# A change to a kernel

A Trainium2 kernel in raw Bass. Each change is traced through the code before it is run; then its result is given, and at the end why.

## The inputs

From the reference program:

~~~python
D_MODEL = 1024
BATCH = 1
SEQ = 512
DEPTH = 2
BRANCH_W = D_MODEL // 2
N_BRANCHES = 3
POOL_WINDOWS = (2, 4, 8, 16)
POOL_GROUPS = 4
POOL_GROUP_W = BRANCH_W // POOL_GROUPS
RET_HEADS = 4
RET_HEAD_DIM = BRANCH_W // RET_HEADS
RET_CHUNK = 128
ROPE_BASE = 10000.0
RWKV_HEAD_DIM = 64
RWKV_HEADS = BRANCH_W // RWKV_HEAD_DIM
RWKV_W_LORA = 64
RWKV_A_LORA = 64
RWKV_SHIFT_W = 3 * BRANCH_W + RWKV_W_LORA + RWKV_A_LORA
IN_SPLIT_SIZES = (BRANCH_W, BRANCH_W, BRANCH_W, BRANCH_W, BRANCH_W, BRANCH_W,
                  RWKV_SHIFT_W, BRANCH_W, N_BRANCHES * D_MODEL)
D_IN = sum(IN_SPLIT_SIZES)
NORM_EPS = 1e-6
RET_NORM_EPS = 1e-5
RWKV_NORM_EPS = 64e-5
D_MIX = D_MODEL
HEAD_DIM = 64
D_SC = D_MIX // 4
D_ATT = D_MIX // 2
D_CC = D_MIX // 4
N_Q_HEADS = D_ATT // HEAD_DIM
N_KV_HEADS = 2
GQA_GROUP = N_Q_HEADS // N_KV_HEADS
SC_WIDTH = 3
CC_WIDTH = 31
WINDOW = 128
BLOCK = 128
ROPE_THETA = 10000.0
D_FF = 2816
LN_EPS = 1e-5
ALPHA = (2.0 * DEPTH) ** 0.25
def setup_inputs(seed=0):
    out = dict(first_inputs(seed))
    for name, value in second_inputs(seed + 1).items():
        if name != "x":
            out[name + "_2"] = value
    return out
def setup_inputs(seed=0):
    import zlib
    import numpy as np
    out = dict(_drawn_inputs(seed))
    spreads = {}
    factors = {'b_ada': 4.332,
     'pool_scale': 3.501,
     'ret_norm_g': 6.714,
     'rwkv_w2': 7.247,
     'rwkv_a0': 7.234,
     'rwkv_k_k': 4.161,
     'rwkv_k_a': 4.036,
     'rwkv_ln_w': 6.194,
     'rwkv_ln_b': 40.415,
     'attn_sink_2': 8.0,
     'cc_conv_b_2': 8.0,
     'cc_ln_g_2': 8.0,
     'cc_ln_b_2': 8.0}
    for name, (base, spread) in spreads.items():
        noise = np.random.default_rng([zlib.crc32(name.encode()), seed]).standard_normal(out[name].shape)
        drawn = base * np.exp(spread * noise) if base else spread * noise
        out[name] = __import__('jax').numpy.asarray(drawn.astype(out[name].dtype))
    for name, factor in factors.items():
        out[name] = (out[name] * factor).astype(out[name].dtype)
    return out
~~~

## The kernel

This version passes the check below. Parts that the changes do not touch are left out, as marked.

~~~python
from contextlib import ExitStack
import itertools
import numpy as np
import concourse.bass as bass
from concourse import mybir
F32 = mybir.dt.float32
FR = mybir.dt.float32r
I32 = mybir.dt.int32
U32 = mybir.dt.uint32
ALU = mybir.AluOpType
ACT = mybir.ActivationFunctionType
AX = mybir.AxisListType
# ... lines 13 to 65 left out
def constants():
# ... lines 67 to 75 left out
    out["misc"] = np.stack([fr[p % 64], sign], 1).astype(np.float32)
# ... lines 77 to 94 left out
    out["reset"] = np.broadcast_to((i % 128 != 0).astype(np.float32), (128, 512)).copy()
    cnt = np.stack([1.0 / np.minimum(i[:16] + 1, w) for w in POOLW]).reshape(-1)
    out["invcnt"] = np.broadcast_to(cnt.astype(np.float32), (128, 64)).copy()
# ... lines 98 to 100 left out
    both = np.stack([np.cos(ang[:64]), np.sin(ang[:64]) * sg[:64]])
# ... lines 102 to 132 left out
        assert key not in self.new, key
# ... lines 134 to 175 left out
class Kernel:
# ... lines 177 to 194 left out
    def col(self, key, j=0):
        c = self.colspec.at[key] + j
        return self.cols[:, c:c + 1]
    def bank(self, key):
        return self.banks[self.bank_of[key]]
# ... lines 200 to 207 left out
    def memory(self):
# ... lines 209 to 220 left out
        self.misc = a("misc", 2)
# ... lines 222 to 232 left out
        self.tmp = [a(f"tmp{i}", 512) for i in range(2)]
# ... lines 234 to 260 left out
        self.qr, self.kr, self.sw = b("qr", 512, c=cw), b("kr", 512, c=cw), b("sw", 512, c=cw)
        self.onat, self.sgr = self.sw, b("sgr", 512, c=cw)
        self.cosr, self.sinr = b("cosr", 512, c=cw), b("sinr", 512, c=cw)
# ... lines 264 to 315 left out
class Lane:
# ... lines 317 to 324 left out
    def up(self, *keys):
        self.n += 1
        for key in keys:
            self.k.marks.put(key, self.name, self.n)
        return self.k.sem(self.name), 1
# ... lines 330 to 335 left out
    def wait_ge(self, *keys):
        if self.serial:
            self.reach(self.name, self.n)
        for key in keys:
            self.reach(*self.k.marks.of(key))
# ... lines 341 to 344 left out
    def load(self, dst, src, key):
        sem = self.k.sem("ld_" + "_".join(map(str, key)))
        self.k.marks.put(key, "ld_" + "_".join(map(str, key)), 16)
        return self.e.dma_start(dst, src).then_inc(sem, 16)
# ... lines 349 to 379 left out
    def steps(self, n=8, mid=None):
        i = self.take()
        for s in range(n):
            if self.paced and s in self.at_steps and self.room():
                self.one()
            if s == n - 1:
                self.spend(i)
            yield
            if mid and s == n // 2 - 1:
                mid()
    def along(self, *ops):
        ops = itertools.chain(*ops)
        for _ in self.steps():
            next(ops, None)
            yield
        drain(ops)
    def now(self, n=8):
        drain(self.steps(n))
# ... lines 398 to 424 left out
ENGINES = ("pe", "dve", "act", "pool")
ALL = lambda name: tuple((name, e) for e in ENGINES)
class TensorE(Lane):
# ... lines 428 to 437 left out
    def bank(self, rota, key):
        slot = rota.take()
        if slot in self.k.slots:
            self.wait_ge(("free", self.k.slots[slot]))
        self.k.slots[slot] = key
        self.k.bank_of[key] = slot
        return self.k.banks[slot]
# ... lines 445 to 483 left out
        for key, p in zip(keys, pieces):
# ... lines 485 to 549 left out
        bank = self.bank(self.ps, ("xT", d))
# ... lines 551 to 586 left out
    def rows(self, l):
        k = self.k
        for i in range(4):
            bank = self.bank(self.ps, ("row", l, i))
            self.wait_ge(("dg", l, i), ("ones",))
            self.e.matmul(bank[:, :], k.ones[:, :], k.tmp[i % 2][:, :], start=True, stop=True).then_inc(*self.up(("row", l, i)))
# ... lines 593 to 595 left out
    def layer_a(self, l, nxt):
# ... lines 597 to 608 left out
        self.at(("ch", l))
# ... lines 610 to 619 left out
    def gate_unit(self, l, n, m):
        yield from self.proj(l, ("bg", l, n, m), 5248 + n * 1024 + m * 128, self.side3 if n else self.pool3)
    def pool(self, l):
        k = self.k
        for g in range(5):
            if 0 < g < 4:
                yield from self.proj(l, ("pu", l, g), g * 128, self.pool3)
            elif g:
                yield from self.gate_unit(l, 0, 0)
# ... lines 629 to 636 left out
    def branch(self, l, n, gates):
# ... lines 638 to 642 left out
        for m2 in range(4):
            for m in (2 * m2, 2 * m2 + 1):
                if m >= gates:
                    yield from self.gate_unit(l, n, m)
            yield from self.gemm([("by", l, n, 2 * m2 + i) for i in range(2)], "w_branch", (l, n), 256 * m2, oh, ol,
                                 lambda d: (("oh", l, n, d), ("ol", l, n, d)), rota, nk=4, by_k=n == 2 and m2 == 0)
    def last_gates(self, l):
        for m in range(8):
            yield from self.gate_unit(l, 2, m)
# ... lines 652 to 670 left out
    def retention(self, l):
        k = self.k
        for h in range(5):
            if h < 4:
                yield from self.proj(l, ("rqk", l, h, 0), 1024 + h * 128, self.side3)
            else:
                yield from self.gate_unit(l, 1, 0)
            if h:
                self.retain(l, h - 1)
            if h < 4:
                yield from self.proj(l, ("rqk", l, h, 1), 1536 + h * 128, self.side3)
            else:
                yield from self.gate_unit(l, 1, 1)
# ... lines 684 to 691 left out
            if h < 4:
                for j in range(4):
                    bank = self.bank(self.side3, ("rs", l, h, j))
                    self.wait_ge(("rot", l, h, 0), ("rot", l, h, 1))
# ... lines 696 to 702 left out
        bank = self.bank(self.side3, ("ro", l, h))
# ... lines 704 to 746 left out
        bank = self.bank(self.small3, key)
# ... lines 748 to 764 left out
        both = lambda p, q: k.AR[q:q + 64, p * 1024:(p + 1) * 1024].rearrange("p (two n) -> p two n", two=2)[:, :, cs]
# ... lines 766 to 773 left out
        bank = self.bank(self.ps, ("ct", at))
# ... lines 775 to 822 left out
        bank = self.bank(self.ps, ("cy", at, 5))
# ... lines 824 to 829 left out
        bank = self.bank(self.ps, ("cW", at))
# ... lines 831 to 838 left out
        bank = self.bank(self.ps, ("cw", at, 5))
# ... lines 840 to 846 left out
        bank = self.bank(self.ps, ("cS", at))
# ... lines 848 to 865 left out
        bank = self.bank(self.ps, ("cY", at))
# ... lines 867 to 886 left out
        bank = self.bank(self.ps, ("cT", (l, c, g)))
# ... lines 888 to 994 left out
        bank = self.bank(self.ps, ("qt", l, t))
# ... lines 996 to 999 left out
        bank = self.bank(self.ps, ("kt", l, a))
# ... lines 1001 to 1014 left out
        bank = self.bank(self.norm1, ("cm", l))
# ... lines 1016 to 1020 left out
        bank = self.bank(self.norm1, ("cv", l))
# ... lines 1022 to 1041 left out
        bank = self.bank(self.rows_rota, ("aot", l, nb))
# ... lines 1043 to 1082 left out
class VectorE(Lane):
    at_steps = (2, 6)
    norm_steps = (54, 60, 63, 64, 66, 71)
    def tt(self, o, a, b, op):
        return self.e.tensor_tensor(o, a, b, op)
    def ts(self, o, a, s1, s2, op0, op1=None):
        return self.e.tensor_scalar(o, a, s1, s2, op0) if op1 is None else self.e.tensor_scalar(o, a, s1, s2, op0, op1)
# ... lines 1090 to 1099 left out
    def program(self):
# ... lines 1101 to 1112 left out
        for t in range(4):
            self.wait_ge(("xr", ("A", 0), t))
            self.ts(k.xs[:, t * 1024:(t + 1) * 1024], k.x_tile(t), k.stat[:, 4 + t:5 + t], None, ALU.mult).then_inc(
# ... lines 1116 to 1122 left out
    def complements(self):
        k = self.k
        for l in range(DEPTH):
            for to, name, n in ((0, "mu_r", 13), (13, "k_a", 4)):
                c = k.colspec.at[(name, l)]
                self.ts(k.less[l][:, to:to + n], k.cols[:, c:c + n], -1.0, 1.0, ALU.mult, ALU.add).then_inc(*self.up(("less", l, to)))
    def angles(self):
# ... lines 1130 to 1134 left out
        self.wait_ge(("misc",))
        self.ts(pos, pos, k.misc[:, 0:1], None, ALU.mult).then_inc(*self.up())
# ... lines 1137 to 1142 left out
        for i, off in enumerate((0.25, 0.0)):
            ang = (k.cosr, k.sinr)[i][:, :]
            self.wait_ge()
            self.ts(turns, pos, float(1 / (2 * np.pi)), off, ALU.mult, ALU.add).then_inc(*self.up())
            yield
            self.wait_ge()
            self.ts(turns, turns, big, None, ALU.add).then_inc(*self.up())
            self.wait_ge()
            self.ts(turns, turns, big, None, ALU.subtract).then_inc(*self.up())
# ... lines 1152 to 1162 left out
            self.ts(ang, ang, float(off * 2 * np.pi), pi, ALU.add, ALU.min).then_inc(*self.up())
            self.wait_ge()
            self.ts(ang, ang, -pi, None, ALU.max).then_inc(*self.up(("ang", i)))
# ... lines 1166 to 1211 left out
    def rows(self, l):
        k = self.k
        for i in range(4):
            c = 16 + 4 * i if i < 2 else 4 * i - 8
            self.wait_ge(("ident",), *([("row", l, i - 2)] if i > 1 else []))
            self.tt(V4(k.tmp[i % 2]), k.ident[:, :].unsqueeze(1).broadcast_to([128, 4, 128]),
# ... lines 1218 to 1226 left out
    def layer_a(self, l, nxt):
# ... lines 1228 to 1238 left out
        self.at(("ch", l))
# ... lines 1240 to 1262 left out
    def gate_unit(self, l, n, m):
        yield from self.steps()
    def pool(self, l):
# ... lines 1266 to 1268 left out
        for g in range(5):
            if g:
                yield from self.steps()
            if g:
                self.wait_ge(("pd", l, g - 1))
                self.stt(sg, k.bank(("pd", l, g - 1))[:, :], k.col(("pool_scale", l), g - 1), sg, ALU.mult, ALU.mult).then_inc(
                    *self.up(("pm", l, g - 1), ("free", ("pd", l, g - 1))))
                self.lower(HALF(k.ol, g - 1), sg, HALF(k.oh, g - 1), [("oh", l, 0, g - 1)], [("ol", l, 0, g - 1)])
            if g == 4:
                break
            src, n, i, w = u, 1, 0, POOLW[g]
            while n < w:
                dst = s[i]
                self.wait_ge(("puc", l, g))
                self.tt(dst[:, n:512], src[:, n:512], src[:, 0:512 - n], ALU.add).then_inc(*self.up())
                self.wait_ge()
                self.e.tensor_copy(dst[:, 0:n], src[:, 0:n]).then_inc(*self.up())
                src, n, i = dst, 2 * n, 1 - i
            dd = s[i]
            self.wait_ge(("wcnt",), *([("pd", l, g - 1)] if g else []))
            self.stt(dd, src, 1.0 / w, u, ALU.mult, ALU.subtract).then_inc(*self.up())
            self.wait_ge()
            self.tt(dd[:, 0:16], src[:, 0:16], k.wcnt[:, g * 16:(g + 1) * 16], ALU.mult).then_inc(*self.up())
            self.wait_ge()
            self.tt(dd[:, 0:16], dd[:, 0:16], u[:, 0:16], ALU.subtract).then_inc(*self.up(("pdd", l, g)))
            if g:
                yield from self.steps()
            self.wait_ge(("pzs", l, g))
            self.tt(sg, k.bank(("pz", l, g))[:, :], sg, ALU.mult).then_inc(*self.up(("free", ("pz", l, g))))
    def branch(self, l, n, gates):
        left = ()
        for m2 in range(4):
            for m in (2 * m2, 2 * m2 + 1):
                if m >= gates:
                    yield from self.along(left)
                    left = ()
            pair = self.out_pair(l, 3) if n == 2 and m2 == 0 else iter(())
            next(pair, None)
            yield from self.along(pair)
            left = self.gated(l, n, m2)
            if n != 1:
                drain(left)
        self.left = left
        if n == 2:
            k = self.k
            self.lower(HALF(k.ml, 7), HALF(k.mrg, 7), HALF(k.mh, 7), [("mh", l, 7)], [("ml", l, 7)])
    def gated(self, l, n, m2):
        k = self.k
        for m in (2 * m2, 2 * m2 + 1):
            s = HALF(k.sg2, m) if n == 2 else k.tmp[m % 2][:, :]
            acc = HALF(k.mrg, m)
            y = ("by", l, n, m)
            self.wait_ge(y, ("bs", l, n, m))
            self.tt(acc if n == 0 else s, s, k.bank(y)[:, :], ALU.mult).then_inc(
                *self.up(("free", y), *([("bt", l, n, m)] if n == 0 else [])))
            yield
            if n:
                self.wait_ge()
                self.tt(acc, acc, s, ALU.add).then_inc(*self.up(("bt", l, n, m)))
                yield
            if n == 2 and m:
                self.lower(HALF(k.ml, m - 1), HALF(k.mrg, m - 1), HALF(k.mh, m - 1), [("mh", l, m - 1)], [("ml", l, m - 1)])
    def last_gates(self, l):
        for m in range(8):
            yield from self.steps()
    def out_part(self, l):
        for p in range(4):
            yield from self.along(self.out_pair(l, p - 1) if p else self.left)
    def out_pair(self, l, p):
        k = self.k
        y, z, key = HALF(k.KH, p), HALF(k.ogs, p), ("og", l, p)
        self.wait_ge(("ogs", l, p))
        self.tt(z, z, k.bank(key)[:, :], ALU.mult).then_inc(*self.up(("free", key)))
        yield
        self.wait_ge(("cyo", (l, 3, p // 2)))
        self.tt(y, y, z, ALU.mult).then_inc(*self.up(("oy", l, p)))
        for _ in range(4):
            yield
        self.lower(HALF(k.ol, p), y, HALF(k.oh, p), [("oh", l, 2, p)], [("ol", l, 2, p)])
    def rope(self, l, h, j):
        k = self.k
        dst = (k.qr, k.kr)[j][:, :]
        sw = k.tmp[j][:, :]
        key = ("rqk", l, h, j)
        bank = k.bank(key)
        self.wait_ge(key, *((("rot", l, 0), ("rot", l, 1)) if l else (("sin", 0),)), *ALL(("ch", l)),
# ... lines 1355 to 1363 stand in the diff
        yield
    def retained(self, l):
        k = self.k
        for _ in range(4):
            yield from self.steps()
        self.vs = self.decayed(l)
        next(self.vs)
    def decayed(self, l):
        k = self.k
        for t in range(4):
            key = ("rv", l, t)
            self.wait_ge(key, ("gam",), *ALL(("ch", l)))
            self.tt(V4(HALF(k.vret, t)), V4(k.bank(key)), k.gam[:, 4 * t:4 * t + 4].unsqueeze(2).broadcast_to([128, 4, 128]),
                    ALU.mult).then_inc(*self.up(("rvv", l, t), ("free", key)))
            yield
    def retention(self, l):
        k = self.k
# ... lines 1381 to 1387 stand in the diff
            if h:
                yield from self.along(self.spread(l, h - 1), itertools.islice(q, 1), self.level(l, h - 1), q)
            else:
                yield from self.along(q)
            if h == 4:
                drain(self.finish(l, 3))
            if h < 4:
                yield from self.along(self.finish_and_rope(l, h))
                self.wait_ge(("rgs", l, h))
                self.tt(k.sgr[:, :], k.bank(("rg", l, h))[:, :], k.sgr[:, :], ALU.mult).then_inc(
                    *self.up(("rgz", l, h), ("free", ("rg", l, h))))
                for j in range(4):
                    self.wait_ge(("rs", l, h, j), ("gmask",), *([("ro", l, h - 1)] if h else []))
                    self.tt(k.pt[:, TRI[j]:TRI[j] + 128], k.bank(("rs", l, h, j))[:, 0:128], k.gmask[:, 128:256],
                            ALU.mult).then_inc(*self.up(("rp", l, h, j), *([("free", ("rs", l, h, 3))] if j == 3 else [])))
                    yield
            yield
        self.at(("rd", l))
    def finish(self, l, h):
        k = self.k
        self.wait_ge(("rt", l, h))
        self.stt(k.sgr[:, :], k.bank(("rt", l, h))[:, :], k.col(("ret_g", l), h), k.sgr[:, :], ALU.mult,
                 ALU.mult).then_inc(*self.up(("ry", l, h), ("free", ("rt", l, h))))
        yield
        self.lower(HALF(k.ol, h), k.sgr[:, :], HALF(k.oh, h), [("oh", l, 1, h)], [("ol", l, 1, h)])
        yield
    def finish_and_rope(self, l, h):
        turn = self.rope(l, h, 1)
# ... lines 1416 to 1422 stand in the diff
        yield from turn
    def spread(self, l, h):
        st, ob = self.k.stat, self.k.bank(("ro", l, h))
        for i in range(4):
            self.wait_ge(("ro", l, h))
            self.e.bn_stats(st[:, 16 + 6 * i:22 + 6 * i], ob[:, i * 128:(i + 1) * 128]).then_inc(*self.up())
        yield
        for i in range(4):
            self.wait_ge()
            self.e.bn_aggr(st[:, 2 * i:2 * i + 2], st[:, 16 + 6 * i:22 + 6 * i]).then_inc(
                *self.up(*([("rst", l, h)] if i == 3 else [])))
        yield
    def level(self, l, h):
        k = self.k
        st, ob = k.stat, k.bank(("ro", l, h))
        for i in range(4):
            self.wait_ge(("rr", l, h), *([("rt", l, h - 1)] if h else []))
            self.ts(k.onat[:, i * 128:(i + 1) * 128], ob[:, i * 128:(i + 1) * 128], st[:, 2 * i:2 * i + 1],
                    st[:, 8 + i:9 + i], ALU.subtract, ALU.mult).then_inc(
                *self.up(*([("rn", l, h), ("free", ("ro", l, h))] if i == 3 else [])))
            if i % 2:
                yield
    def shifted(self, key, mu, out, done):
        k = self.k
        self.wait_ge(("ppc", key))
        self.stt(out, k.bank(key)[:, :], mu, k.PP[:, 0:512], ALU.mult, ALU.add).then_inc(*self.up(("pp", key), ("free", key), *done))
    def rwkv(self, l):
        k = self.k
        RT = [x[:, :] for x in k.RT]
        self.shifted(("wa", l), k.less[l][:, 12:13], k.wa[:, :], [("wam", l)])
        yield
        for p in range(4):
            mu = lambda n: k.col((n, l), p)
            sg, cum = RT[0], RT[1]
            self.wait_ge(("wsg", l, p), ("reset", l))
            self.e.tensor_tensor_scan(cum, k.reset[:, :], sg, 0.0, ALU.mult, ALU.add).then_inc(*self.up())
            c4 = cum.rearrange("p (c n) -> p c n", c=4)
            e4 = k.em[:, 16 * p:16 * p + 16]
            self.wait_ge()
            self.e.tensor_copy(e4[:, 12:16], c4[:, :, 63]).then_inc(*self.up())
            self.wait_ge()
            self.tt(e4[:, 8:12], c4[:, :, 127], e4[:, 12:16], ALU.subtract).then_inc(*self.up())
            self.wait_ge()
            self.e.tensor_copy(e4[:, 4:8], c4[:, :, 127]).then_inc(*self.up())
            self.wait_ge()
            self.tt(c4, c4, e4[:, 12:16].unsqueeze(2).broadcast_to([128, 4, 128]), ALU.subtract).then_inc(*self.up())
            self.wait_ge()
            self.tt(sg, cum, sg, ALU.subtract).then_inc(*self.up(("wcum", l, p)))
            E1, E2, E3 = RT[2], RT[1], RT[0]
            r = RT[3]
            self.shifted(("wr", l, p), k.less[l][:, p:p + 1], r, [])
            AR = k.AR[:, p * 1024:(p + 1) * 1024]
            self.wait_ge(("wE", l, p))
            self.tt(AR[:, 512:1024], r, E1, ALU.mult).then_inc(*self.up())
            if p:
                self.now()
            if p and not l:
                next(self.spare, None)
            yield
            self.now()
            if p and not l:
                next(self.spare, None)
            if p:
                yield
            kt = RT[4]
            self.shifted(("wk", l, p), k.less[l][:, 4 + p:5 + p], kt, [])
            a = RT[5]
            kk, q, am = RT[7], RT[6], RT[2]
            self.wait_ge()
            self.ts(kk, kt, mu("k_k"), None, ALU.mult).then_inc(*self.up(("wkk", l, p)))
            if not p:
                yield
            self.now()
            self.wait_ge(("wq", l, p))
            self.ts(k.nq[:, :], k.bank(("wq", l, p))[:, 0:8], 1e-24, None, ALU.max).then_inc(
                *self.up(("wqm", l, p), ("free", ("wq", l, p))))
            self.wait_ge(("wk_a", l, p))
            self.tt(kt, am, kt, ALU.mult).then_inc(*self.up())
            self.wait_ge()
            self.stt(r, r, mu("r_k"), kt, ALU.mult, ALU.mult).then_inc(*self.up(("wrk", l, p)))
# ... lines 1503 to 1534 left out
    def chunk(self, l, c, g):
# ... lines 1536 to 1542 left out
        self.wait_ge(("gmask",), ("m1",), *([] if c or g else ALL(("ch", l))))
# ... lines 1544 to 1612 left out
    def moments(self, l, c, g):
# ... lines 1614 to 1621 left out
        self.ts(hs[:, 0:4], hs[:, 0:4], 1.0 / 64, None, ALU.mult).then_inc(*self.up())
# ... lines 1623 to 1639 left out
        key = ("cT", (l, c, g))
# ... lines 1641 to 1672 left out
    def add(self, l, half, t):
        k = self.k
        tm, key = k.tmp[t % 2][:, :], ("wo", l, half, t)
# ... lines 1676 to 1704 left out
    def ffn(self, l, name, ln, nxt, eps):
# ... lines 1706 to 1709 left out
        for m in range(NFF):
# ... lines 1711 to 1715 left out
            tm = k.tmp[m % 2][:, :]
# ... lines 1717 to 1767 left out
    def mixer(self, l):
# ... lines 1769 to 1771 left out
        self.wait_ge(*ALL(st))
# ... lines 1773 to 1807 left out
    def rope_q(self, l, t):
        k = self.k
        heads = lambda y: y[:, :].rearrange("p (a h n) -> p a h n", a=1, h=8)
        tab = lambda j: k.rtab[:, 128 * t + 64 * j:128 * t + 64 * j + 64].rearrange("p (a h n) -> p a h n", a=1, h=1).broadcast_to(
# ... lines 1812 to 1814 left out
        self.turned_by(o, heads(k.qs), x, tab(0), tab(1))
        self.tt(o, o, heads(k.qs), ALU.add).then_inc(*self.up(("qn", l, t), ("free", ("q", l, t))))
    def rope_k(self, l, a):
        k = self.k
        heads = lambda y: y.rearrange("p (t h n) -> p t h n", t=2, h=2)
        tab = lambda j: k.rtab[:, 256 * a:256 * a + 256].rearrange("p (t c h n) -> p t c h n", t=2, c=2, h=1)[:, :, j, :, :].broadcast_to(
# ... lines 1821 to 1824 left out
        self.turned_by(o, tm, x, tab(0), tab(1))
        self.tt(o, o, tm, ALU.add).then_inc(*self.up(("kn", l, a)))
    def conv_pair(self, l, j):
        k = self.k
        cp = k.ccp[:, :].rearrange("p (j n) -> p j n", j=2)
        yield from self.steps()
        yield from self.steps()
# ... lines 1832 to 1834 left out
    def out_half(self, l):
        for n, _ in enumerate(self.steps(), 1):
# ... lines 1837 to 1839 left out
        yield from self.steps()
# ... lines 1841 to 1843 left out
    def short_conv(self, l):
# ... lines 1845 to 1847 left out
        for j in range(2):
            for n, _ in enumerate(self.steps(), 1):
# ... lines 1850 to 1852 left out
            yield from self.steps()
# ... lines 1854 to 1856 left out
            for n, _ in enumerate(self.steps(), 1):
                self.wait_ge()
                if n == 1:
                    self.ts(z[1], sp[:, j, 0:512], k.col(("sc", l, 0), j), None, ALU.mult).then_inc(*self.up())
# ... lines 1861 to 1868 left out
    def wide_conv(self, l):
        k = self.k
        cp = k.ccp[:, :].rearrange("p (j n) -> p j n", j=2)
        for j in range(2):
            ac = HALF(k.acc, j)
            self.wait_ge()
            self.ts(ac, cp[:, j, 0:512], k.col(("cc", l, 0), j), k.col(("cc_b", l), j), ALU.mult, ALU.add).then_inc(*self.up())
# ... lines 1876 to 1887 left out
        self.ts(z[:, 0:512], k.bank(("cv", l))[:, :], 1e-5, None, ALU.add).then_inc(*self.up(("cve", l), ("free", ("cv", l))))
# ... lines 1889 to 1916 left out
        key = ("aot", l, nb)
        self.lower(v8(k.xl8), k.bank(key)[:, :].rearrange("p (j n) -> p j n", j=4), v8(k.xh8), [("xah", l, nb)],
                   [("free", key)] + ([("xl", l, j) for j in range(2, 6)] if nb == 3 else []))
    def scores(self, l, nb, half, k0, nk):
# ... lines 1921 to 1935 left out
        self.ts(s[:, 4:8], s[:, 0:4], -1.0, None, ALU.mult).then_inc(*self.up())
# ... lines 1937 to 1956 left out
class ScalarE(Lane):
# ... lines 1958 to 1961 left out
    def halve(self, i, n):
        self.wait_raw(n)
        self.wait_ge(*([("used", i - RING)] if i >= RING else []))
        self.e.copy(self.k.halves(i)[0], self.k.raw_unit(n)).then_inc(*self.up(("hi", i)))
    def program(self):
# ... lines 1967 to 1971 left out
        self.e.copy(k.c2[:, :].rearrange("p (d two) -> p d two", two=2)[:, :, 0], k.cact[:, 0:8]).then_inc(*self.up(("c2h",)))
# ... lines 1973 to 2001 left out
    def ada(self, l, blocks):
        k = self.k
        for q in blocks:
# ... lines 2005 to 2009 left out
            self.e.copy(k.gate[0:2, 512:1024], k.bank(key)[0:2, :]).then_inc(*self.up(("adr", l, q), ("free", key)))
# ... lines 2011 to 2013 left out
            self.e.copy(HALF(k.gate, q - 4), k.bank(key)[:, :]).then_inc(*self.up(("gate", l, q - 4), ("free", key)))
            yield
    def rows(self, l):
        k = self.k
        for i in range(4):
            key = ("row", l, i)
            self.wait_ge(key, *([("ol", l - 1, 2, 3)] if l else []))
            self.e.copy(HALF(k.KH, i), k.bank(key)[:, :]).then_inc(*self.up(("rowc", l, i), ("free", key)))
            yield
    def layer_a(self, l, nxt):
# ... lines 2024 to 2027 left out
        for i in used[1:]:
            self.spend(i)
        self.wait_ge(("x", st, 3), *([("xd", t) for t in range(4)] if l else []))
        side = itertools.chain(self.pool(l), self.branch(l, 0, 1))
        mix(self.rwkv(l), whole(side), 37, 18)
        drain(side)
        self.at(("ch", l))
        side = itertools.chain(self.retained(l), weave(itertools.chain(
            self.retention(l), self.last_gates(l), self.branch(l, 1, 2)), self.adas_of(l), 8))
        self.paced = True
        mix(self.chunks(l), side, 132, SIDE[l])
        drain(side)
        self.at(("out", l))
        drain(self.out_part(l))
        self.paced = False
        drain(weave(self.branch(l, 2, 8), self.rows(l + 1) if l + 1 < DEPTH else iter(()), 8))
        self.at(("wo", l))
        self.w_out(l, nxt)
    def gate_unit(self, l, n, m):
        k = self.k
        yield from self.steps()
        key = ("bg", l, n, m)
        if n == 2:
            self.wait_ge(key, *ALL(("rd", l)))
            o = HALF(k.sg2, m)
        else:
            self.wait_ge(key, *([("bt", l, n, m - 2)] if m > 1 else [("bt", l, 0, m + 6)] if n else [("xo", l - 1, 1, 3)] if l else []))
            o = k.tmp[m % 2][:, :]
        self.act(o, k.bank(key)[:, :], ACT.Sigmoid).then_inc(*self.up(("bs", l, n, m), ("free", key)))
    def pool(self, l):
        k = self.k
        u, sg = k.pt1[:, 1024:1536], k.pt1[:, 1536:2048]
        for g in range(5):
            if 0 < g < 4:
                yield from self.steps()
            elif g:
                yield from self.gate_unit(l, 0, 0)
            if g:
                self.wait_ge(("pm", l, g - 1), ("hT", ("A", l), 3, 1) if l else ("xT", 7))
                self.e.copy(HALF(k.oh, g - 1), sg).then_inc(*self.up(("oh", l, 0, g - 1)))
            if g == 4:
                break
            self.wait_ge(("pu", l, g), *([("pdd", l, g - 1)] if g else []))
            self.e.copy(u, k.bank(("pu", l, g))[:, :]).then_inc(*self.up(("puc", l, g), ("free", ("pu", l, g))))
            if g:
                yield from self.steps()
            self.wait_ge(("pz", l, g), *([("ol", l, 0, g - 1)] if g else []))
            self.act(sg, k.bank(("pz", l, g))[:, :], ACT.Sigmoid).then_inc(*self.up(("pzs", l, g)))
    def branch(self, l, n, gates):
        k = self.k
        for m2 in range(4):
            for m in (2 * m2, 2 * m2 + 1):
                if m >= gates:
                    yield from self.gate_unit(l, n, m)
            yield from self.along(self.out_pair(l, 3) if n == 2 and m2 == 0 else ())
            if n == 2:
                for m in (2 * m2, 2 * m2 + 1):
                    self.wait_ge(("bt", l, 2, m), ("cY", (l, 3, 1)))
                    self.e.copy(HALF(k.mh, m), HALF(k.mrg, m)).then_inc(*self.up(("mh", l, m)))
    def last_gates(self, l):
        for m in range(8):
            yield from self.gate_unit(l, 2, m)
    def out_part(self, l):
        k = self.k
        for p in range(4):
            yield from self.along(self.out_pair(l, p - 1) if p else ())
            key = ("og", l, p)
            self.wait_ge(key, *ALL(("rd", l)))
            self.act(HALF(k.ogs, p), k.bank(key)[:, :], ACT.Sigmoid).then_inc(*self.up(("ogs", l, p)))
    def out_pair(self, l, p):
        for _ in range(3):
            yield
        self.wait_ge(("oy", l, p), ("by", l, 1, 7))
        self.e.copy(HALF(self.k.oh, p), HALF(self.k.KH, p)).then_inc(*self.up(("oh", l, 2, p)))
    def retained(self, l):
        if l == 0:
            self.sines(l)
        for _ in range(4):
            yield from self.steps()
    def retention(self, l):
# ... lines 2108 to 2116 stand in the diff
                for j in range(4):
                    if j < 3:
                        key = ("rs", l, h, j)
                        n = 512 - 128 * j
                        self.wait_ge(key, ("rp", l, h, j))
                        self.e.copy(k.pt[:, TRI[j] + 128:TRI[j] + n], k.bank(key)[:, 128:n]).then_inc(
                            *self.up(("rpc", l, h, j), ("free", key)))
                    else:
                        self.mark(("rpc", l, h, j))
                    yield
            else:
# ... lines 2128 to 2133 stand in the diff
            yield
        self.wait_ge(("ry", l, h), *ALL(("ch", l)))
        self.e.copy(HALF(k.oh, h), k.sgr[:, :]).then_inc(*self.up(("oh", l, 1, h)))
    def shifted(self, key, mu, before):
        k = self.k
        self.wait_ge(key, *before)
        self.act(k.PP[:, 1:513], k.bank(key)[:, :], ACT.Identity, scale=mu).then_inc(*self.up(("ppc", key)))
    def rwkv(self, l):
        k = self.k
        RT = [x[:, :] for x in k.RT]
        self.shifted(("wa", l), k.col(("mu_wa", l)), [("pp0", l)])
        self.wait_ge(("wam", l))
        self.act(k.wa[0:64, :], k.wa[0:64, :], ACT.Tanh).then_inc(*self.up(("wat", l)))
        yield
        last = ("wa", l)
        for p in range(4):
            mu = lambda n: k.col((n, l), p)
            sg, cum = RT[0], RT[1]
            key = ("ww", l, p)
            self.wait_ge(key)
            self.act(sg, k.bank(key)[:, :], ACT.Sigmoid, bias=mu("w0")).then_inc(*self.up(("wsg", l, p), ("free", key)))
            e4 = k.em[:, 16 * p:16 * p + 16]
            self.wait_ge(("wcum", l, p))
            self.act(e4[:, 0:4], e4[:, 12:16], ACT.Exp, scale=-KAPPA).then_inc(*self.up())
            self.wait_ge()
            self.act(e4[:, 4:12], e4[:, 4:12], ACT.Exp, scale=-KAPPA).then_inc(*self.up())
            self.wait_ge()
            self.act(RT[2], cum, ACT.Exp, scale=-KAPPA).then_inc(*self.up())
            self.wait_ge()
            self.act(sg, sg, ACT.Exp, scale=-KAPPA).then_inc(*self.up())
            self.wait_ge()
            self.act(cum, cum, ACT.Exp, scale=KAPPA).then_inc(*self.up(("wE", l, p)))
            self.shifted(("wr", l, p), mu("mu_r"), [("pp", last)])
            if p:
                self.now()
            yield
            self.now()
            if p:
                yield
            self.shifted(("wk", l, p), mu("mu_k"), [("pp", ("wr", l, p))])
            key = ("wA", l, p)
            self.wait_ge(key)
            self.act(RT[5], k.bank(key)[:, :], ACT.Sigmoid, bias=mu("a0")).then_inc(*self.up(("wa_", l, p), ("free", key)))
            self.wait_ge(("wkk", l, p))
            self.act(RT[6], RT[7], ACT.Square).then_inc(*self.up(("wsq", l, p)))
            if not p:
                yield
            self.wait_ge(("less", l, 13))
            self.act(RT[2], RT[5], ACT.Identity, bias=k.less[l][:, 13 + p:14 + p], scale=mu("k_a")).then_inc(*self.up(("wk_a", l, p)))
            self.now()
            yield
            yield
            self.shifted(("wv", l, p), mu("mu_v"), [("pp", ("wk", l, p))])
            last = ("wv", l, p)
            for _ in range(5):
                yield
            key = ("wvt", l, p)
            vn = k.VN[:, :].rearrange("p (c q n) -> p c q n", c=4, q=4)[:, :, p, :]
            self.wait_ge(key)
            self.e.copy(vn, k.bank(key)[:, :].rearrange("p (c n) -> p c n", c=4)).then_inc(*self.up(("wvn", l, p), ("free", key)))
            self.wait_ge(("wbc", l, p))
    def sines(self, l):
        k = self.k
        for i, x in enumerate((k.cosr[:, :], k.sinr[:, :])):
            self.wait_ge(("ang", i))
            self.act(x, x, ACT.Sin).then_inc(*self.up(("sin", i)))
    def chunk(self, l, c, g):
        k = self.k
        at, last = (l, c, g), (l, c - 1 + g, 1 - g)
        X, Y, U, V = k.X, k.Y, k.U[:, 0:256], k.U[:, 256:512]
        before = [("cY", last)] if c or g else ALL(("ch", l))
        yield
        key = ("ct", at)
        self.wait_ge(key, *before)
        self.e.copy(V, k.bank(key)[:, 0:256]).then_inc(*self.up(("cv", at, 0), ("free", key)))
        yield
        for lv, n in LEVELS:
            key = ("cy", at, lv)
            self.wait_ge(key, ("cz", l))
            self.e.copy(FOUR_PART(Y[:, 0:256], 0, n), TIGHT(k.bank(key)[:, 0:128], n)).then_inc(*self.up(("cyy", at, lv), ("free", key)))
            if lv in (1, 2):
# ... lines 2215 to 2217 left out
                self.e.copy(o[:, :], k.bank(key)[:, 0:256]).then_inc(*self.up(("cnn", name, at), ("free", key)))
# ... lines 2219 to 2222 left out
        key = ("cy", at, 5)
        self.wait_ge(key)
        self.e.copy(Y[64:128, 0:256], k.bank(key)[64:128, 0:256]).then_inc(*self.up(("cyy", at, 5), ("free", key)))
        key = ("cW", at)
        self.wait_ge(key)
        self.e.copy(Y[:, 256:512], k.bank(key)[:, 0:256]).then_inc(*self.up(("cWW", at), ("free", key)))
        self.wait_ge(("cu", at, 5), *([("cvar", last)] if c or g else []))
        self.e.copy(X[64:128, 0:256], U[64:128, :]).then_inc(*self.up(("cXX", at)))
        yield
        key = ("cw", at, 5)
        self.wait_ge(key)
        self.e.copy(X[0:64, 0:256], k.bank(key)[0:64, 0:256]).then_inc(*self.up(("cX", at), ("free", key)))
        yield
        key = ("cS", at)
        self.wait_ge(key)
        self.e.copy(Y[:, 0:256], k.bank(key)[:, 0:256]).then_inc(*self.up(("cSA", at), ("free", key)))
# ... lines 2239 to 2242 left out
        key = ("cT", (l, c, g))
# ... lines 2244 to 2265 left out
    def turn(self, st, t):
        k = self.k
        for d4 in range(2):
# ... lines 2269 to 2271 left out
            self.e.copy(o(k.hh), k.bank(key)[:, :].rearrange("p (d n) -> p d n", d=4)).then_inc(*self.up(("hh", st, t, d4)))
# ... lines 2273 to 2281 left out
    def ffn(self, l, name, nxt):
# ... lines 2283 to 2286 left out
        for m in range(NFF):
# ... lines 2288 to 2292 left out
            tm = k.tmp[m % 2][:, :]
            key = ("fg", st, m)
            self.wait_ge(key, *([("fl", st, m - 2)] if m > 1 else ALL(st)))
            self.act(tm, k.bank(key)[:, :], ACT.Silu).then_inc(*self.up(("fs", st, m), ("free", key)))
            self.wait_ge(("fm", st, m))
            self.e.copy(HALF(k.fh, m), tm).then_inc(*self.up(("fh", st, m)))
# ... lines 2299 to 2316 left out
    def mixer(self, l):
# ... lines 2318 to 2320 left out
        self.wait_ge(*ALL(st))
# ... lines 2322 to 2354 left out
    def turned_q(self, l, t):
        k = self.k
        q = k.qT[:, :].rearrange("p (n c) -> p n c", n=4)[:, :, t * 128:(t + 1) * 128]
        key = ("qt", l, t)
        self.wait_ge(key)
        self.e.copy(q, k.bank(key)[:, :].rearrange("p (n c) -> p n c", n=4)).then_inc(*self.up(("qT", l, t), ("free", key)))
    def turned_k(self, l, a):
        k = self.k
        key = ("kt", l, a)
        self.wait_ge(key)
        self.e.copy(k.kT[:, 256 * a:256 * a + 256], k.bank(key)[:, 0:256]).then_inc(*self.up(("kT", l, a), ("free", key)))
    def value(self, l, a):
        k = self.k
        key = ("kv", l, a)
        self.wait_ge(key, ("kn", l, a))
        self.e.copy(k.v2[:, 256 * a:256 * a + 256].rearrange("p (t n) -> p t n", t=2),
                    k.bank(key)[:, :].rearrange("p (t c n) -> p t c n", t=2, c=2)[:, :, 1, :]).then_inc(*self.up(("vv", l, a), ("free", key)))
    def conv_pair(self, l, j):
        k = self.k
        key = ("cgt", l, j)
        yield from self.steps()
        self.wait_ge(key, *([("cuu", l, 0)] if j else []))
        self.act(k.t3[0][:, :], k.bank(key)[:, :], ACT.Sigmoid).then_inc(*self.up(("cgs", l, j), ("free", key)))
        yield from self.steps()
    def out_half(self, l):
        yield from self.steps()
        yield from self.steps()
# ... lines 2382 to 2384 left out
    def short_conv(self, l):
        k = self.k
        z = [x[:, :] for x in k.t3]
        for j in range(2):
            yield from self.steps()
            key = ("sc", l, j, 0)
            self.wait_ge(key, ("scz", l, 0) if j else ("cuu", l, 1))
            self.e.copy(z[0], k.bank(key)[:, :]).then_inc(*self.up(("scs", l, j), ("free", key)))
            yield from self.steps()
            yield from self.steps()
            self.wait_ge(("scy", l, j))
            self.e.copy(HALF(k.xh8, j), z[1]).then_inc(*self.up(("xh", l, j)))
    def wide_conv(self, l):
# ... lines 2398 to 2407 left out
        for j in range(2):
# ... lines 2409 to 2412 left out
            self.e.copy(HALF(k.xh8, 6 + j), ac).then_inc(*self.up(("xh", l, 6 + j)))
# ... lines 2414 to 2428 left out
    def copy_ao(self, l, nb):
        k = self.k
        v8 = lambda x: x[:, 1024:3072].rearrange("p (j n) -> p j n", j=4)[:, :, nb * 128:(nb + 1) * 128]
        key = ("aot", l, nb)
        self.wait_ge(key)
        self.e.copy(v8(k.xh8), k.bank(key)[:, :].rearrange("p (j n) -> p j n", j=4)).then_inc(
# ... lines 2435 to 2447 left out
    def values(self, l, nb, half, k0, nk):
# ... lines 2449 to 2451 left out
        def turned(i):
# ... lines 2453 to 2455 left out
            self.e.copy(k.prT[(n0 + i) % 3][:, 0:nk * 128], k.bank(("at", at, i))[:, 0:nk * 128]).then_inc(
# ... lines 2457 to 2464 left out
class Pool(Lane):
# ... lines 2466 to 2471 left out
    def steps(self, n=8, mid=None):
        for s in range(n):
            yield
            if mid and s == n // 2 - 1:
                mid()
# ... lines 2477 to 2496 left out
    def layer_a(self, l, nxt):
# ... lines 2498 to 2512 left out
        self.at(("ch", l))
        self.wait_ge(*ALL(("ch", l)))
        if l:
            self.load(k.cosr[:, :], A["rot"][0], ("rot", l, 0))
            self.load(k.sinr[:, :], A["rot"][1], ("rot", l, 1))
# ... lines 2518 to 2523 left out
        self.wait_ge(*ALL(("out", l)))
# ... lines 2525 to 2528 left out
        if l == DEPTH - 1:
            self.wait_ge(*ALL(("wo", l)))
# ... lines 2531 to 2542 left out
    def last_gates(self, l):
        yield from self.steps(64)
    def branch(self, l, n, gates):
        yield from self.steps(32 + 8 * (8 - gates))
    def retained(self, l):
        yield from self.steps(32)
    def retention(self, l):
        k, st = self.k, self.k.stat
        for h in range(5):
            yield from self.steps(8)
            if h == l == 0:
                self.wait_ge(("sin", 0), ("tab",))
                self.load(k.A["rot"][0], k.cosr[:, :], ("rotd", 0))
                self.load(k.A["rot"][1], k.sinr[:, :], ("rotd", 1))
# ... lines 2557 to 2562 left out
            yield from self.steps(8)
            if h < 4:
                yield from self.steps(12)
# ... lines 2566 to 2568 left out
    def chunk(self, l, c, g):
        for at in [(l, c - 1 + g, 1 - g)] if c or g else []:
            self.root_of(at)
        yield from self.steps(15)
# ... lines 2573 to 2580 left out
    def rows(self, st, l, ln):
        k, A = self.k, self.k.A
        self.at(("pj", st))
        self.wait_ge(*ALL(("pj", st)))
# ... lines 2585 to 2594 left out
    def mixer(self, l):
# ... lines 2596 to 2598 left out
        self.wait_ge(*ALL(st))
# ... lines 2600 to 2608 left out
class Sync(Lane):
# ... lines 2610 to 2622 left out
    def program(self):
# ... lines 2624 to 2636 left out
        self.load(k.misc[:, :], A["misc"], ("misc",))
# ... lines 2638 to 2668 left out
def kernel(**inputs):
# ... lines 2670 to 2687 left out
    def declare(nc, nu):
# ... lines 2689 to 2693 left out
        A["rot"] = nc.dram_tensor("rot", (2, 128, 512), F32, kind="Internal").ap()
# ... lines 2695 to 2702 left out
~~~

## The check

Each version is built for the chip and then run in the instruction-level simulator with its race detector on. The run must end, and the outputs must be finite and agree with the reference within bounds. A version can fail by a data race, a semaphore race, a deadlock, NaN or inf, wrong values, a read of memory that it has not written, or a refusal by the build. The simulator fills memory that was never written with NaN and refuses most reads of bytes that still belong to an earlier tile.

## Change 1, to the kernel above

~~~diff
--- before.py
+++ after.py
@@ -1355,9 +1355,8 @@
                      *([("rs", l, h - 1, 3)] if h else []))
         self.tt(dst, bank[:, :], k.cosr[:, :], ALU.mult).then_inc(*self.up())
         yield
-        self.tt(sw[0:64, :], bank[64:128, :], k.sinr[64:128, :], ALU.mult).then_inc(*self.up())
-        yield
-        self.tt(sw[64:128, :], bank[0:64, :], k.sinr[0:64, :], ALU.mult).then_inc(*self.up(("free", key)))
+        self.wait_ge(("rsw", l, h, j))
+        self.tt(sw, sw, k.sinr[:, :], ALU.mult).then_inc(*self.up(("free", key)))
         yield
         self.wait_ge()
         self.tt(dst, dst, sw, ALU.add).then_inc(*self.up(("rot", l, h, j)))
@@ -1381,7 +1380,7 @@
         if l == 0:
             drain(self.spare)
             self.wait_ge(("sin", 1))
-            self.ts(k.sinr[:, :], k.sinr[:, :], k.misc[:, 1:2], -1.0, ALU.mult, ALU.mult).then_inc(*self.up(("tab",)))
+            self.ts(k.sinr[:, :], k.sinr[:, :], k.misc[:, 1:2], None, ALU.mult).then_inc(*self.up(("tab",)))
         for h in range(5):
             yield from self.along(self.vs if h == 0 else ())
             q = self.rope(l, h, 0) if h < 4 else ()
@@ -1416,7 +1415,6 @@
         if h:
             end = self.finish(l, h - 1)
             yield next(turn)
-            yield
             yield next(end)
             yield from turn
             drain(end)
@@ -2108,9 +2106,9 @@
         k = self.k
         for h in range(5):
             yield from self.steps() if h < 4 else self.gate_unit(l, 1, 0)
-            yield from self.steps() if h < 4 else self.gate_unit(l, 1, 1)
+            yield from self.along(self.halves_of(l, h, 0)) if h < 4 else self.gate_unit(l, 1, 1)
             if h < 4:
-                yield from self.along(self.out_head(l, h - 1) if h else ())
+                yield from self.along(self.halves_of(l, h, 1), self.out_head(l, h - 1) if h else ())
                 key = ("rg", l, h)
                 self.wait_ge(key, *ALL(("ch", l)), *([("ol", l, 1, h - 1)] if h else []))
                 self.act(k.sgr[:, :], k.bank(key)[:, :], ACT.Sigmoid).then_inc(*self.up(("rgs", l, h)))
@@ -2128,6 +2126,13 @@
                 drain(self.out_head(l, 3))
             yield
         self.at(("rd", l))
+    def halves_of(self, l, h, j):
+        k = self.k
+        key, sw = ("rqk", l, h, j), k.tmp[j]
+        self.wait_ge(key, *ALL(("ch", l)), *([("rot", l, h - 1, j)] if h else []))
+        for q in (0, 64):
+            self.e.copy(sw[q:q + 64, :], k.bank(key)[64 - q:128 - q, :]).then_inc(*self.up(*([("rsw", l, h, j)] if q else [])))
+            yield
     def out_head(self, l, h):
         k = self.k
         for _ in range(4):
~~~

### Trace

1. The hunks, in order.
- `rope`: two half-tile multiplies out of the PSUM bank are replaced by `wait_ge(("rsw", l, h, j))` and one in-place `tt(sw, sw, k.sinr)`, which carries `("free", key)`. One yield goes. `sw` is `k.tmp[j]`.
- VectorE `retention`: the `-1.0` factor on `sinr` is dropped.
- `finish_and_rope`: one bare `yield` is removed.
- ScalarE `retention`: one `steps()` becomes `along(halves_of(l, h, 0))`, and `along(out_head)` becomes `along(halves_of(l, h, 1), out_head)`.
- New `halves_of`: two ScalarE copies from bank `("rqk", l, h, j)` into `k.tmp[j]` with halves swapped. The second copy marks `rsw`.

2. Values. Let s = sin times `misc[:, 1]`, with frequency `fr[p % 64]`.
- Old table: T[p] = -s[p]. For p < 64 the old code gave sw[p] = bank[p+64] * T[p+64] = -bank[p+64] * s[p+64].
- New code: sw[p] = bank[p+64] * s[p].
- These agree when sign[p+64] = -sign[p]. The definition of `sign` is left out, but a rotation needs opposite signs on the two halves, and the frequencies repeat with period 64.
- The upper half follows in the same way. The copy indices are q=0: `sw[0:64]` from `bank[64:128]`, and q=64: `sw[64:128]` from `bank[0:64]`.
- The DRAM `rot` table is stored after `("tab",)`, so layer 1 receives the same unflipped table. The arithmetic is unchanged.

3. Operand legality. ScalarE may read PSUM and write SBUF. The copies start at partitions 0 and 64 and span 64 partitions. The new `tt` has two SBUF inputs, `sw` and `sinr`, both starting at partition 0. That meets the Vector rule that the start partitions be equal. `ts` with `s2=None` and no `op1` takes the single-op branch of `ts`. No memory is added, so no refusal is visible.

4. Who now reads bank `("rqk", l, h, j)`?
- VectorE: `self.wait_ge(key, ...tables..., *ALL(("ch", l)), *([("rs", l, h - 1, 3)] if h else []))`, then `tt(dst, bank[:, :], k.cosr[:, :])`. This reads all 128 partitions of the bank. Its `up()` carries no key.
- ScalarE: `self.wait_ge(key, *ALL(("ch", l)), *([("rot", l, h - 1, j)] if h else []))`, then two copies reading quadrants 2–3 and then 0–1 of the same bank.
- Before the change only VectorE read this bank.

5. Is either read ordered after the other? Trip l=0, h=0, j=0.
- VectorE waits on `key`, `("sin", 0)` and `ch`. `("sin", 0)` is a ScalarE mark from `sines`, which runs in `retained`, earlier than `halves_of`.
- ScalarE waits on `key` and `ch` only.
- VectorE's wait on `rsw` stands after the cos multiply, in front of the sin multiply. It orders the copies before the second instruction, not before the first.
- The cos multiply has no mark, so ScalarE cannot wait on it by key.

Trip h=2, j=1: ScalarE adds `("rot", l, 1, 1)`, the previous head's result. VectorE adds `("rs", l, 1, 3)`, a TensorE mark. Neither names the other engine's read of this bank. Trip h=3 has the same form.

6. Does an indirect edge close it? The body of `one()`, called by `steps` when paced, is left out. It belongs to the weight ring (`hi`, `used`). The printed placement can still be counted.
- VectorE's `along(spread, islice(q, 1), level, q)` for h=1: `spread` takes steps 1–2, and the cos multiply is at step 3. `level` follows and waits on `("rr", l, 0)`, whose producer is left out.
- ScalarE's copies are at steps 1 and 2 of the same unit.
- For h=0, `along(q)` puts the cos multiply at step 1, the same step as ScalarE's first copy.
- For j=1, `yield next(turn)` or `yield from turn` also puts it at step 1.
- The chunk code interleaved by `mix` exchanges marks between the two engines, but those sit between units and not between these two reads by design.

No printed line orders the cos multiply against the copies. Both are released by the same TensorE mark `key`.

7. Do two reads matter? The Trainium skill, page "PSUM — Partial Sum Buffer", states that two different engines on the same bank and quadrant at once raise a collision error. It includes a ScalarE read against a VectorE read, and says colliding readers mostly get wrong data. VectorE's read covers all four quadrants, so it shares quadrants with both copies. This is a PSUM bank conflict that nothing orders, first at l=0, h=0, j=0.

The nearby code avoids this pattern. The ScalarE copy of `rs` waits on `("rp", l, h, j)`, and `value` waits on `("kn", l, a)` before it reads the shared bank.

8. The free mark. `("free", key)` now rides on the sin multiply.
- That instruction waits on `rsw`, the increment of the second copy, so ScalarE's reads precede it on ScalarE's counter.
- The cos multiply is an earlier count on VectorE's counter.
- TensorE's reuse of the `side3` slot stays behind both readers, and this question closes on `wait_ge(("rsw", l, h, j))`.

9. Writes to `k.tmp[j]` by ScalarE.
- For h > 0, `("rot", l, h - 1, j)` is the add that last read `sw`, so the overwrite is safe.
- For h = 0, `ALL(("ch", l))` covers `gated` of branch 0, which is drained before `ch` because `n != 1`.
- Afterwards `gate_unit(l, 1, 0)` at h=4 writes `tmp[0]`. ScalarE has by then passed `("rp", l, 3, j)`, which VectorE marks after `finish_and_rope(l, 3)` and therefore after both adds.
- Every byte of `sw` is written by the two copies before VectorE reads it.

10. Step budgets after the yield changes.
- `rope` now has 4 yields, one fewer than before.
- `finish_and_rope` with h > 0 yields 1 + 1 + 3 = 5 times, within 8 steps.
- ScalarE's third unit has 2 copies at steps 1–2, then the 4 yields of `out_head`, so its copy lands at step 7 instead of step 5.
- VectorE runs `finish` up to `ry` at step 2, then `rsw` at step 3, and reaches `drain(end)`, whose `lower` needs `oh`, at step 6. VectorE can therefore block on ScalarE's step 7 work.
- ScalarE's steps 3–7 may include chunk instructions that wait on VectorE. The `mix` ratios are left out, so a cycle is possible but cannot be shown.
- `ry` itself is issued before that block, so `out_head`'s direct wait is met.

11. Weighing. Values, legality, `tmp` reuse and the free mark hold. A deadlock at step 10 is only possible and would arise at h ≥ 1. The unordered pair of step 5 is present in the semaphore structure and arises earlier, at h=0 of layer 0: ScalarE's copies and VectorE's cos multiply read one bank, gated only by `key`. The forecast is that the race detector reports this PSUM bank conflict first.

Verdict before the run: it fails with a data race (chance of passing: 14 in 100).

### Result

The version failed with a data race.

~~~text
PsumBankConflict: PSUM bank conflict (core 0): DVE READ(bank0) and the earlier Activation READ(bank0) both use PSUM bank 0, partitions 0-31, and nothing orders them: the earlier instruction is Activation instruction #156 and engine DVE is only synchronized with Activation instructions through #153.
Prior Instruction I-27965 : ACT TensorCopy out=[dt.float32@tmp0_set+32768:[[512, 64], [1, 512]]] in=[dt.float32@bank0_set:[[512, 64], [1, 512]]]  update:S[act]++1
Current Instruction I-21110 : DVE TensorTensor wait:S[dve]>=293 out=[dt.float32@qr_set:[[512, 128], [1, 512]]] in=[dt.float32@bank0_set:[[512, 128], [1, 512]], dt.float32@cosr_set:[[512, 128], [1, 512]]] op=AluOpType.mult  update:S[dve]++1
~~~

## Trying a fix

Step 5 found it: Activation #156 is the `q=64` copy of bank0 into `tmp0`, and DVE, synchronized only through #153, is at the `cosr` multiply. That multiply must wait on `rsw`. Both copies then belong in one step, and `lower` after step 10's delayed `oh` copy.

~~~diff
--- before.py
+++ after.py
@@ -1354,7 +1354,7 @@
         self.wait_ge(key, *((("rot", l, 0), ("rot", l, 1)) if l else (("sin", 0),)), *ALL(("ch", l)),
                      *([("rs", l, h - 1, 3)] if h else []))
+        self.wait_ge(("rsw", l, h, j))
         self.tt(dst, bank[:, :], k.cosr[:, :], ALU.mult).then_inc(*self.up())
         yield
-        self.wait_ge(("rsw", l, h, j))
         self.tt(sw, sw, k.sinr[:, :], ALU.mult).then_inc(*self.up(("free", key)))
         yield
@@ -1416,6 +1416,8 @@
             end = self.finish(l, h - 1)
             yield next(turn)
+            yield
             yield next(end)
             yield from turn
+            yield
             drain(end)
         yield from turn
@@ -2133,5 +2135,5 @@
         for q in (0, 64):
             self.e.copy(sw[q:q + 64, :], k.bank(key)[64 - q:128 - q, :]).then_inc(*self.up(*([("rsw", l, h, j)] if q else [])))
-            yield
+        yield
     def out_head(self, l, h):
         k = self.k
~~~

Both VectorE multiplies now follow both ScalarE copies, so the bank has one reader at a time and `free` still follows all reads. The earlier wait could close a cycle through interleaved chunk work. Issuing both copies in step 1, where the earliest `cosr` multiply stands, avoids it. The two yields put `ry` at step 3 and `lower` at step 7, after ScalarE's `oh` copy at step 6. Left-out pacing remains the risk. Chance of passing: 82 in 100.

The patched version passed the check.

The pass confirms that `rsw` before the cosine multiply removes the conflict; the patched version was not run on a chip. The patch cures the fault. "must wait on `rsw`" is too strong: ordering the copies after that multiply would also separate the reads. One yield put back is a line of the change undone. It is not shown that a cycle would have closed without the step hunks; that part rests on the left-out pacing.

## Why change 1 failed

The rule is in the Trainium skill, "PSUM — Partial Sum Buffer", and the message agrees with it: two engines on one bank and quadrant at once collide, read against read included, and colliding readers mostly get wrong data. A chip would be harmed whenever the reads overlap in time (not run). In the passing kernel the cosine multiply was safe because VectorE alone read the bank.

The trace in hindsight. The forecast was right. Steps 5 and 7 decided it: the `rsw` wait covers only the sine multiply, and the skill's rule makes two reads a conflict. Step 7's "first at l=0, h=0, j=0" is confirmed only for j = 0 (`qr`, `tmp0`); the message prints neither layer nor head. Step 10 miscounts, though the verdict does not turn on it: after the change `rope` has three yields, not four, `finish_and_rope` with h > 0 yields 1 + 1 + 2 = 4 times, and `drain(end)` is reached at step 5, not step 6. Step 6 is also wrong to place the chunk marks only between units: `along` yields at every step, so chunk work may come between steps, as step 10 itself says; the body of `mix` is left out.

Step 2 rested on the left-out `sign`, step 6 on `one()` and the `rr` producer, and step 10 on the left-out `SIDE` ratios. The message settles step 6 for the pair it names: no indirect edge closed it. The patched version keeps the dropped `-1.0` and passed, so the values agree. It puts `lower` back at step 7 and issues both copies in one step, so its pass does not settle whether step 10's cycle would have closed.

To carry over. When a change gives a PSUM bank a second reading engine, list every instruction of each engine that touches the bank and check that waits order it against the other engine's accesses to the same quadrants, reads against reads included. A wait placed before a later instruction does not cover an earlier read.
